# A change to a kernel

A Trainium2 kernel in Tile for eight cores. Each change is traced through the code before it is run; then its result is given, and at the end why.

## The inputs

From the reference program:

~~~python
D_MODEL = 2048
BATCH = 1
SEQ = 256
DEPTH = 1
SGU_GROUPS = 8
SGU_WIDTH = 1024
SGU_GROUP_DIM = SGU_WIDTH // SGU_GROUPS
CHUNK = 128
DIFF_HEADS = 8
DIFF_HEAD_DIM = 64
DIFF_V_DIM = 2 * DIFF_HEAD_DIM
DIFF_QK_WIDTH = DIFF_HEADS * 2 * DIFF_HEAD_DIM
DIFF_WIDTH = DIFF_HEADS * DIFF_V_DIM
Q_BLOCK = 128
N_BRANCHES = 2
IN_COLS = 2 * SGU_WIDTH + 2 * DIFF_QK_WIDTH + DIFF_WIDTH + N_BRANCHES * D_MODEL
N_GROUPS = 4
EXPERTS_PER_GROUP = 4
N_EXPERTS = N_GROUPS * EXPERTS_PER_GROUP
EXPERT_FF = 512
TOP_K_IN_GROUP = 2
RMS_EPS = 1e-6
LN_EPS = 1e-5
kernel_name = "hybrid_sgu_diffattn_hmoe_encoder"
_drawn_inputs = setup_float32
def setup_float32(seed: int = 0) -> dict:
    key = jax.random.key(0)
    ks = jax.random.split(key, 24)
    f32 = jnp.float32
    def nrm(k, shape, scale):
        return jax.random.normal(k, shape, f32) * scale
    L, D = DEPTH, D_MODEL
    return {
        "x": nrm(ks[0], (BATCH, SEQ, D), 1.0),
        "norm1_g": 1.0 + nrm(ks[1], (L, D), 0.02),
        "w_in": nrm(ks[2], (L, D, IN_COLS), D ** -0.5),
        "b_gate": nrm(ks[3], (L, N_BRANCHES, D), 0.02),
        "sgu_ln_g": 1.0 + nrm(ks[4], (L, SGU_WIDTH), 0.02),
        "sgu_ln_b": nrm(ks[5], (L, SGU_WIDTH), 0.02),
        "sgu_w": nrm(ks[6], (L, SGU_GROUPS, CHUNK, CHUNK), CHUNK ** -0.5),
        "sgu_b": 1.0 + nrm(ks[7], (L, SGU_GROUPS, CHUNK), 0.02),
        "lam_q1": nrm(ks[8], (L, DIFF_HEAD_DIM), 0.1),
        "lam_k1": nrm(ks[9], (L, DIFF_HEAD_DIM), 0.1),
        "lam_q2": nrm(ks[10], (L, DIFF_HEAD_DIM), 0.1),
        "lam_k2": nrm(ks[11], (L, DIFF_HEAD_DIM), 0.1),
        "diff_norm_g": 1.0 + nrm(ks[12], (L, DIFF_V_DIM), 0.02),
        "w_proj_a": nrm(ks[13], (L, SGU_WIDTH, D), SGU_WIDTH ** -0.5),
        "w_proj_b": nrm(ks[14], (L, DIFF_WIDTH, D), DIFF_WIDTH ** -0.5),
        "w_out": nrm(ks[15], (L, D, D), D ** -0.5),
        "norm2_g": 1.0 + nrm(ks[16], (L, D), 0.02),
        "router_g_w": nrm(ks[17], (L, D, N_GROUPS), D ** -0.5),
        "router_g_b": nrm(ks[18], (L, N_GROUPS), 0.01),
        "router_e_w": nrm(ks[19], (L, D, N_EXPERTS), D ** -0.5),
        "router_e_b": nrm(ks[20], (L, N_EXPERTS), 0.01),
        "w1": nrm(ks[21], (L, N_EXPERTS, D, EXPERT_FF), D ** -0.5),
        "w3": nrm(ks[22], (L, N_EXPERTS, D, EXPERT_FF), D ** -0.5),
        "w2": nrm(ks[23], (L, N_EXPERTS, EXPERT_FF, D), EXPERT_FF ** -0.5),
        "final_g": 1.0 + nrm(jax.random.fold_in(key, 99), (D,), 0.02),
    }
def setup_float32(seed=0):
    import zlib
    import numpy as np
    out = dict(_drawn_inputs(seed))
    spreads = {}
    factors = {'b_gate': 5.726,
     'sgu_ln_g': 25.725,
     'sgu_ln_b': 25.371,
     'sgu_b': 23.414,
     'lam_k1': 12.298,
     'lam_q2': 4.567,
     'diff_norm_g': 24.237,
     'router_g_b': 23.279,
     'router_e_b': 42.534,
     'final_g': 8.104,
     'norm2_g': 8.0}
    for name, (base, spread) in spreads.items():
        noise = np.random.default_rng([zlib.crc32(name.encode()), seed]).standard_normal(out[name].shape)
        drawn = base * np.exp(spread * noise) if base else spread * noise
        out[name] = __import__('jax').numpy.asarray(drawn.astype(out[name].dtype))
    for name, factor in factors.items():
        out[name] = (out[name] * factor).astype(out[name].dtype)
    return out
def setup_inputs():
    return {k: jnp.asarray(v).astype(jnp.bfloat16) for k, v in setup_float32(0).items()}
~~~

## The kernel

This version passes the check below.

~~~python
import concourse.bass as bass
from concourse import mybir
from concourse import masks
from concourse.libnrt import PhysicalAddress, get_dma_mask_from_physical, logical_to_physical_core_id
ALL = ("core_a", "core_b", "hbm")
def input_shard_spec():
    return {
        "b_gate": (None, None, ALL),
        "sgu_ln_g": (None, ALL),
        "sgu_ln_b": (None, ALL),
        "sgu_w": (None, ALL, None, None),
        "sgu_b": (None, ALL, None),
        "w_proj_a": (None, None, ALL),
        "w_proj_b": (None, None, ALL),
        "w_out": (None, None, ALL),
        "norm2_g": (None, ALL),
        "router_g_w": (None, ALL, None),
        "router_e_w": (None, ALL, None),
        "w1": (None, None, None, ("core_a", "core_b")),
        "w3": (None, None, None, ("core_a", "core_b")),
        "w2": (None, None, None, ALL),
        "final_g": (ALL,),
    }
def kernel(tc, ins, outs):
    nc = tc.nc
    A = mybir.AluOpType
    F = mybir.ActivationFunctionType
    X = mybir.AxisListType.X
    bf, f16, f32, i32 = mybir.dt.bfloat16, mybir.dt.float16, mybir.dt.float32, mybir.dt.int32
    V, S, P, T, SY = nc.vector, nc.scalar, nc.gpsimd, nc.tensor, nc.sync
    out = outs[0]
    def ts(o, i, s1, o0, s2=None, o1=None, eng=None):
        if s2 is None:
            (eng or V).tensor_scalar(o, i, s1, None, o0)
        else:
            (eng or V).tensor_scalar(o, i, s1, s2, o0, o1)
    def tt(o, a, b, op, eng=None):
        return (eng or V).tensor_tensor(o, a, b, op)
    def stt(o, a, s, b, o0, o1, eng=None):
        return (eng or V).scalar_tensor_tensor(o, a, s, b, o0, o1)
    def act(o, i, func=F.Copy, **kw):
        return S.activation(o, i, func, **kw)
    with tc.sbuf_pool(name="rx", bufs=1) as rx, tc.sbuf_pool(name="w", bufs=1) as wp, \
            tc.sbuf_pool(name="sm", bufs=1) as sm, tc.psum_pool(name="ps", bufs=1) as pp:
        p1 = tc.sbuf_pool(name="p1", bufs=1)
        p1_ = p1.__enter__()
        def w8(shape, dt, name):
            return wp.tile(shape, dt, name=name, tag="w8", bufs=12)
        def mmt(name):
            return pp.tile([128, 512], f32, name=name, tag="mm", bufs=6)
        def tpt(shape, dt, name):
            return pp.tile(shape, dt, name=name, tag="tp", bufs=2)
        st_all = rx.tile([128, 8, 4], f32, name="st_all")
        a_all = rx.tile([128, 8, 2, 256], bf, name="a_all")
        b_all = rx.tile([128, 8, 2, 256], bf, name="b_all")
        m_all0 = [rx.tile([128, 8, 2, 128], bf, name=f"m_all0{h}") for h in range(2)]
        m_all1 = [rx.tile([128, 8, 2, 128], bf, name=f"m_all1{h}") for h in range(2)]
        lg_all = rx.tile([128, 8, 42], f32, name="lg_all")
        xg_all = [rx.tile([128, 8, 256], bf, name=f"xg_all{h}") for h in range(2)]
        hid_all = [[rx.tile([128, 8, 256], bf, name=f"hid_all{s}{pr}") for pr in range(2)] for s in range(2)]
        fin_all = [rx.tile([128, 8, 128], f32, name=f"fin_all{h}") for h in range(2)]
        fss_all = rx.tile([128, 8, 2], f32, name="fss_all")
        shared = [t[:] for t in (st_all, a_all, b_all, m_all0[0], m_all0[1], m_all1[0], m_all1[1], lg_all, xg_all[0], xg_all[1],
                                 hid_all[0][0], hid_all[0][1], hid_all[1][0], hid_all[1][1], fin_all[0], fin_all[1], fss_all)]
        with tc.collective(replica_groups=[list(range(8))], shared_outs=shared, sems=22) as cc:
            sems = list(cc.sems)
            def gather(i, dst, src, pat="R p f -> S p R f"):
                inc = cc.remote_dma_broadcast_einops(dst, src, remote_sem=sems[i], repeat=pat)
                cc.wait_inc(sems[i], inc, acquire=[dst])
            wq = []
            def emit_w(n, after=None):
                for _ in range(min(n, len(wq))):
                    load(*wq.pop(0), after=after)
                    after = None
            def exchange(i, dst, src):
                engines = set()
                for arm in tc.SwitchCoreId([mybir.EngineType.Pool], n=512):
                    there = logical_to_physical_core_id(arm.logical ^ 1, arm.node_id_4, trn_type="TRN2")
                    mask = get_dma_mask_from_physical(arm.pa.phys, there)
                    to = PhysicalAddress.from_phys(there, node_id=arm.node_id_4)
                    engines.add(bin(mask).count("1"))
                    cc.remote_dma(dst, src, remote_sem=sems[i], pid=to.pnc, routing_id=to.rid, dma_engine_mask=mask)
                assert len(engines) == 1
                cc.wait_inc(sems[i], engines.pop(), acquire=[dst])
            order = tc.manual_schedule()
            order.__enter__()
            junk = sm.tile([128, 512], bf, name="junk")
            V.memset(junk[:], 0.0)
            act(junk[:, 0:1], junk[:, 0:1], F.Tanh)
            def keep_warm(n):
                p = mmt("pwarm")
                for _ in range(n):
                    T.matmul(p[:], lhsT=junk[:, 0:128], rhs=junk[:], start=True, stop=True)
            DEPTH = [3]
            queued = []
            def load(dst, src, after=None):
                d = SY.dma_start(out=dst, in_=src)
                for prev in ([queued[-DEPTH[0]]] if len(queued) >= DEPTH[0] else []) + ([after] if after is not None else []):
                    tc.add_manual_dep(d.ins, prev.ins.name, mybir.DependencyInfo(
                        mybir.DependencyClass.Sync, mybir.DependencyReason.DATA), reason="load queue depth")
                queued.append(d)
                return d
            pid = SY.partition_id()
            rows = p1_.tile([32, 128], bf, name="rows")
            V.memset(rows[:], 0.0)
            half, cpair = pid % 2, (pid // 2) * 256
            xt = w8([128, 2, 2048], bf, "xt")
            xsrc = ins["x"][0].rearrange("(h t) d -> t h d", t=128)
            winh = ins["w_in"][0].rearrange("(e k p) n -> p e k n", e=2, p=128)
            def wsrc(e, ks, col):
                return winh[:, bass.ds(half if e == 0 else 1 - half, 1), ks, col].rearrange("p e k n -> p (e k) n")
            def xload(j):
                e = half if j < 2 else 1 - half
                load(xt[:, :, j * 512:(j + 1) * 512], xsrc[:, :, bass.ds(e * 1024 + (j % 2) * 512, 512)])
            qk = w8([128, 2, 8, 256], bf, "qk")
            g1r = p1_.tile([16, 128], bf, name="g1r")
            spid = S.partition_id()
            g1s = ins["norm1_g"][0, :].rearrange("(e k p) -> k e p", e=2, p=128)
            for e in range(2):
                S.dma_start(out=g1r[8 * e:8 * e + 8, :].unsqueeze(1), in_=g1s[:, bass.ds(spid % 2 if e == 0 else 1 - spid % 2, 1), :])
            for j in range(2):
                ks = slice(4 * j, 4 * j + 4)
                xload(j)
                load(qk[:, 0, ks], wsrc(0, ks, bass.ds(cpair + 2048, 256)))
            for j in range(2):
                ks = slice(4 * j, 4 * j + 4)
                load(qk[:, 1, ks], wsrc(0, ks, bass.ds(cpair + 3072, 256)))
            vv = w8([128, 8, 2, 256], bf, "vv")
            for j in range(2):
                ks = slice(4 * j, 4 * j + 4)
                xload(2 + j)
                load(vv[:, ks, 0, :], wsrc(0, ks, bass.ds(cpair + 1024, 256)))
                load(vv[:, ks, 1, :], wsrc(0, ks, bass.ds(cpair + 4096, 256)))
            hhi = w8([128, 16, 256], f16, "hhi")
            hlo = w8([128, 8, 256], f16, "hlo")
            wu = wp.tile([128, 8, 256], bf, name="wu", tag="w4", bufs=3)
            for j in range(2):
                ks = slice(4 * j, 4 * j + 4)
                load(wu[:, ks], wsrc(0, ks, bass.ds(cpair, 256)))
            wg = [w8([128, 16, 256], bf, f"wg{b}") for b in range(2)]
            for b in range(2):
                for j in range(4):
                    ks = slice(4 * (j % 2), 4 * (j % 2) + 4)
                    load(wg[b][:, 4 * j:4 * j + 4], wsrc(j // 2, ks, bass.ds(pid * 256 + 5120 + 2048 * b, 256)))
            wo = w8([128, 8, 2, 256], bf, "wo")
            wa = wp.tile([128, 8, 256], bf, name="wa", tag="w4", bufs=3)
            wb = wp.tile([128, 8, 256], bf, name="wb", tag="w4", bufs=3)
            for w, n in ((wa, "w_proj_a"), (wb, "w_proj_b")):
                for j in range(2):
                    rs = slice(4 * j, 4 * j + 4)
                    load(w[:, rs], ins[n][0].rearrange("(r p) n -> p r n", p=128)[:, rs])
            for j in range(4):
                rs = slice(2 * j, 2 * j + 2)
                load(wo[:, rs], ins["w_out"][0].rearrange("(r m p) n -> p r m n", p=128, m=2)[:, rs])
            xs = sm.tile([128, 2, 256], bf, name="xs")
            load(xs[:], xsrc[:, :, bass.ds(pid * 256, 256)])
            idf = sm.tile([128, 128], f32, name="idf")
            masks.make_identity(nc, idf[:])
            idb = sm.tile([128, 128], bf, name="idb")
            V.tensor_copy(idb[:], idf[:])
            P.dma_start(out=rows[16:18, :], in_=ins["norm2_g"][0, :].rearrange("(k p) -> k p", p=128))
            P.dma_start(out=rows[18:22, :], in_=ins["b_gate"][0].rearrange("b (k p) -> (b k) p", p=128))
            P.dma_start(out=rows[22:23, :], in_=ins["diff_norm_g"][:, :])
            sw = p1_.tile([128, 128], bf, name="sw")
            P.dma_start(out=sw[:], in_=ins["sgu_w"][0, 0])
            dist = p1_.tile([128, 2, 256], f32, name="dist", tag="t2", bufs=2)
            P.iota(dist[:], pattern=[[-128, 2], [1, 256]], base=0, channel_multiplier=-1, allow_small_or_imprecise_dtypes=True)
            lamt = p1_.tile([128, 4, 64], bf, name="lamt")
            for i, n in enumerate(("lam_q1", "lam_k1", "lam_q2", "lam_k2")):
                P.dma_start(out=lamt[:, i, :], in_=ins[n][0, :].partition_broadcast(128))
            lng = p1_.tile([128, 2, 128], bf, name="lng")
            P.dma_start(out=lng[:, 0, :], in_=ins["sgu_ln_g"][0, :].partition_broadcast(128))
            P.dma_start(out=lng[:, 1, :], in_=ins["sgu_ln_b"][0, :].partition_broadcast(128))
            sbr = p1_.tile([1, 128], bf, name="sbr")
            P.dma_start(out=sbr[:], in_=ins["sgu_b"][0, :, :])
            onef = sm.tile([128, 128], f32, name="onef")
            V.memset(onef[:], 1.0)
            oneb = sm.tile([128, 128], bf, name="oneb")
            V.memset(oneb[:], 1.0)
            sgn = sm.tile([128, 2, 4], f32, name="sgn")
            base = sm.tile([128, 2, 4], f32, name="base")
            for g in range(4):
                V.memset(sgn[:, :, g:g + 1], 1.0 if g % 2 == 0 else -1.0)
                V.memset(base[:, :, g:g + 1], (0.0, 255.0, 256.0, 511.0)[g])
            nhalf = sm.tile([128, 2], f32, name="nhalf")
            V.memset(nhalf[:], -0.5)
            slopes = sm.tile([128, 8], f32, name="slopes")
            for h in range(8):
                V.memset(slopes[:, h:h + 1], -(2.0 ** -(h + 1)))
            vpid = V.partition_id()
            slope = sm.tile([128, 1], f32, name="slope")
            V.tensor_copy(slope[:], slopes[:, bass.ds(vpid, 1)])
            albi = p1_.tile([128, 2, 256], bf, name="albi")
            cols = sm.tile([128, 32], f32, name="cols")
            ssx = sm.tile([128, 2], f32, name="ssx")
            xbn = sm.tile([128, 2, 6], f32, name="xbn")
            xmv = sm.tile([128, 2], f32, name="xmv")
            vhalf, shalf = vpid % 2, spid % 2
            f32v = lambda t: t[:].rearrange("p a b -> p (a b)").bitcast(f32)
            def sv(t, o, n):
                v = t[:].rearrange("p a b -> p (a b)")
                return (v if t.dtype == f32 else v.bitcast(f32))[:, o:o + n]
            qrecv, krecv, vrecv, urecv = f32v(hid_all[0][0])[:, 0:258], f32v(hid_all[0][1])[:, 0:256], f32v(hid_all[1][0])[:, 0:512], \
                f32v(hid_all[1][1])[:, 0:256]
            qsend = lg_all[:].rearrange("p a b -> p (a b)")[:, 0:258]
            ksend, vsend = f32v(xg_all[0])[:, 0:256], f32v(xg_all[1])[:, 0:512]
            usend = fin_all[0][:].rearrange("p a b -> p (a b)")[:, 0:256]
            keep_warm(7)
            ptr = mmt("ptr")
            ptb = ptr[:, 0:16].bitcast(bf)
            T.transpose(ptb[:, 0:16], g1r[:], idb[0:16, 0:16])
            V.tensor_copy(cols[:, 0:16], ptb[:, 0:16])
            def xpose(j):
                tps = []
                for e in range(2):
                    if j % 2:
                        tps.append(tpt([128, 2, 256], bf, f"tp{j}{e}"))
                    else:
                        t = mmt(f"tp{j}{e}")
                        tps.append(t[:, 0:256].bitcast(bf).rearrange("p (k f) -> p k f", k=2))
                tp = [tps[kk % 2][:, kk // 2, :] for kk in range(4)]
                for kk in range(4):
                    for h in range(2):
                        T.transpose(tp[kk][:, h * 128:(h + 1) * 128], xt[:, h, (4 * j + kk) * 128:(4 * j + kk + 1) * 128], idb[:])
                for kk in range(4):
                    k = 4 * j + kk
                    act(hhi[:, k, :], tp[kk], F.Copy, scale=cols[:, k:k + 1])
                    if j < 2:
                        stt(hlo[:, k, :], tp[kk], cols[:, k:k + 1], hhi[:, k, :], A.mult, A.subtract)
                if j < 2:
                    act(junk[:], xt[:, 0, j * 512:(j + 1) * 512], F.Square, accum_out=ssx[:, j:j + 1])
            def chproj(p, w, k0=0, k1=8):
                for k in range(k0, k1):
                    for j, hx in enumerate((hhi, hlo)):
                        for e in range(2):
                            T.matmul(p[:, e * 256:(e + 1) * 256], lhsT=w[:, k, e * 128:(e + 1) * 128], rhs=hx[:, k, :],
                                     start=k == 0 and j == 0 and e == 0, stop=k == 7 and j == 1, skip_group_check=True)
            pq = mmt("pq")
            xpose(0)
            xpose(1)
            for j in range(2):
                V.bn_stats(xbn[:, j, :], xt[:, 1, j * 512:(j + 1) * 512])
            chproj(pq, qk[:, 0])
            V.tensor_reduce(qsend[:, 256:257], ssx[:], X, A.add)
            V.bn_aggr(xmv[:], xbn[:])
            tt(xmv[:, 0:1], xmv[:, 0:1], xmv[:, 0:1], A.mult)
            tt(xmv[:, 0:1], xmv[:, 0:1], xmv[:, 1:2], A.add)
            ts(qsend[:, 257:258], xmv[:, 0:1], 1024.0, A.mult)
            act(qsend[:, 0:256], pq[:, bass.ds((1 - shalf) * 256, 256)], F.Copy, scale=0.125)
            exchange(15, qrecv, qsend)
            qT = p1_.tile([128, 256], f32, name="qT", tag="t1", bufs=2)
            kT = p1_.tile([128, 256], f32, name="kT", tag="t1", bufs=2)
            xpose(2)
            pk = mmt("pk")
            chproj(pk, qk[:, 1])
            rstd = sm.tile([128, 2], f32, name="rstd")
            tt(rstd[:], qsend[:, 256:258], qrecv[:, 256:258], A.add)
            ts(rstd[:], rstd[:], 1.0 / 2048, A.mult, 1e-6, A.add)
            tt(rstd[:], rstd[:], nhalf[:], A.pow, eng=P)
            stt(qT[:], pq[:, bass.ds(vhalf * 256, 256)], 0.125, qrecv[:, 0:256], A.mult, A.add)
            diag = sv(fin_all[0], 256, 256).rearrange("p (h f) -> p h f", h=2)
            for h in range(2):
                ts(diag[:, h, :], idf[:], rstd[:, h:h + 1], A.mult)
            upper = sm.tile([128, 128], bf, name="upper")
            masks.make_upper_triangular(nc, upper[:], val=1.0, diag=False)
            jcol = sm.tile([128, 4], f32, name="jcol")
            P.iota(jcol[:], pattern=[[128, 4]], base=0, channel_multiplier=1, allow_small_or_imprecise_dtypes=True)
            act(ksend, pk[:, bass.ds((1 - shalf) * 256, 256)])
            exchange(16, krecv, ksend)
            xpose(3)
            ptr2 = mmt("ptr2")
            ptb2 = ptr2[:, 0:16].bitcast(bf)
            T.transpose(ptb2[:, 0:32], rows[:], idb[0:32, 0:32])
            V.tensor_copy(cols[:, 16:23], ptb2[:, 16:23])
            prb = mmt("prb")
            T.matmul(prb[:, 0:256], lhsT=onef[:], rhs=diag[:], start=True, stop=True)
            rbd = p1_.tile([128, 256], f32, name="rbd")
            V.tensor_copy(rbd[:], prb[:, 0:256])
            swt_ps = ptr2[:, 64:128].bitcast(bf)
            T.transpose(swt_ps, sw[:], idb[:])
            swt = p1_.tile([128, 128], f32, name="swt")
            V.tensor_copy(swt[:], swt_ps)
            tt(qT[:], qT[:], rbd[:], A.mult)
            tt(kT[:], pk[:, bass.ds(vhalf * 256, 256)], krecv, A.add)
            tt(kT[:], kT[:], rbd[:], A.mult)
            stt(dist[:], dist[:], -1.0, dist[:], A.mult, A.max)
            ts(albi[:], dist[:], slope[:], A.mult)
            lamp = sv(hid_all[1][0], 512, 128).rearrange("p (a b) -> p a b", a=2)
            tt(lamp, lamt[:, 0::2, :], lamt[:, 1::2, :], A.mult)
            lams = sm.tile([128, 2], f32, name="lams")
            V.tensor_reduce(lams[:], lamp, X, A.add)
            act(lams[:], lams[:], F.Exp)
            nlam = sm.tile([128, 1], f32, name="nlam")
            stt(nlam[:], lams[:, 1:2], -0.2, lams[:, 0:1], A.add, A.subtract)
            bgh = sm.tile([128, 4], f32, name="bgh")
            ts(bgh[:], cols[:, 18:22], 0.5, A.mult)
            dgc = sm.tile([128, 1], f32, name="dgc")
            ts(dgc[:], cols[:, 22:23], 0.4, A.mult)
            vab = sv(hid_all[0][0], 512, 512).rearrange("p (h i c) -> p h i c", h=2, i=2)
            vs4 = vsend.rearrange("p (h i c) -> p h i c", h=2, i=2)
            vr4 = vrecv.rearrange("p (h i c) -> p h i c", h=2, i=2)
            def vproj(h):
                pv = mmt(f"pv{h}")
                for k in range(8):
                    for i, hx in enumerate((hhi, hlo)):
                        T.matmul(pv[:], lhsT=hx[:, k, h * 128:(h + 1) * 128], rhs=vv[:, k, :, :],
                                 start=k == 0 and i == 0, stop=k == 7 and i == 1)
                pv4 = pv[:].rearrange("p (i e c) -> p i e c", i=2, e=2)
                act(vs4[:, h].unsqueeze(2), pv4[:, :, bass.ds(1 - shalf, 1), :], F.Copy, scale=rstd[:, h:h + 1])
                exchange((17, 19)[h], vrecv[:, h * 256:(h + 1) * 256], vsend[:, h * 256:(h + 1) * 256])
                return pv4
            def vsum(h, pv4):
                stt(vab[:, h].unsqueeze(2), pv4[:, :, bass.ds(vhalf, 1), :], rstd[:, h:h + 1], vr4[:, h].unsqueeze(2), A.mult, A.add)
            def gelu2(o, x, q):
                act(q, x, F.Square)
                ts(q, q, 0.044715, A.mult, 1.0, A.add)
                tt(q, q, x, A.mult)
                act(q, q, F.Tanh, scale=0.7978845608028654)
                stt(o, q, 1.0, x, A.add, A.mult)
            pv0 = vproj(0)
            rbc = sm.tile([128, 20], bf, name="rbc")
            P.dma_start(out=rbc[:, 0:4], in_=ins["router_g_b"][0, :].partition_broadcast(128))
            P.dma_start(out=rbc[:, 4:20], in_=ins["router_e_b"][0, :].partition_broadcast(128))
            rw = sm.tile([128, 2, 20], bf, name="rw")
            P.dma_start(out=rw[:, :, 0:4], in_=ins["router_g_w"][0].rearrange("(m p) n -> p m n", p=128))
            P.dma_start(out=rw[:, :, 4:20], in_=ins["router_e_w"][0].rearrange("(m p) n -> p m n", p=128))
            fg = sm.tile([128, 256], bf, name="fg")
            P.dma_start(out=fg[:], in_=ins["final_g"][:].partition_broadcast(128))
            psc = [mmt(f"psc{m}") for m in range(2)]
            for m in range(2):
                for h in range(2):
                    T.matmul(psc[m][:, h * 256:(h + 1) * 256], lhsT=idb[:], rhs=albi[:, h, :], start=True, stop=False)
                    T.matmul(psc[m][:, h * 256:(h + 1) * 256], lhsT=qT[64 * m:64 * m + 64, h * 128:(h + 1) * 128],
                             rhs=kT[64 * m:64 * m + 64, :], start=False, stop=True)
            nmx = sm.tile([128, 2, 2], f32, name="nmx")
            ssm = sm.tile([128, 2, 2], f32, name="ssm")
            ex = p1_.tile([128, 2, 2, 256], f32, name="ex", tag="t4")
            wt = p1_.tile([128, 2, 256], f32, name="wt", tag="t2", bufs=2)
            for m in range(2):
                V.tensor_reduce(nmx[:, m, :], psc[m][:].rearrange("p (h k) -> p h k", h=2), X, A.max, negate=True)
                for h in range(2):
                    act(ex[:, m, h, :], psc[m][:, h * 256:(h + 1) * 256], F.Exp, bias=nmx[:, m, h:h + 1],
                        accum_out=ssm[:, m, h:h + 1])
            vsum(0, pv0)
            for m in range(2):
                V.reciprocal(ssm[:, m, :], ssm[:, m, :])
            tt(ssm[:, 1, :], ssm[:, 1, :], nlam[:].to_broadcast([128, 2]), A.mult)
            for h in range(2):
                ts(ex[:, 1, h, :], ex[:, 1, h, :], ssm[:, 1, h:h + 1], A.mult)
                stt(wt[:, h, :], ex[:, 0, h, :], ssm[:, 0, h:h + 1], ex[:, 1, h, :], A.mult, A.add)
            gv = p1_.tile([128, 2, 128], f32, name="gv")
            st = sm.tile([128, 2, 2], f32, name="st")
            bnv = sm.tile([128, 2, 6], f32, name="bnv")
            def sgu_stats(h):
                gelu2(gv[:, h, :], vab[:, h, 0, :], sv(hid_all[0][1], 256 + 128 * h, 128))
                V.bn_stats(bnv[:, h, :], gv[:, h, :])
                return V.bn_aggr(st[:, h, :], bnv[:, h, :])
            sgu_stats(0)
            pv1 = vproj(1)
            wts = p1_.tile([128, 2, 256], f32, name="wts", tag="t2", bufs=2)
            wtp = mmt("wtp")
            for kh in range(2):
                for h in range(2):
                    T.transpose(wtp[:, kh * 256 + h * 128:kh * 256 + (h + 1) * 128], wt[:, h, kh * 128:(kh + 1) * 128], idf[:])
            V.tensor_copy(wts[:, 0, :], wtp[:, 0:256])
            act(wts[:, 1, :], wtp[:, 256:512])
            vsum(1, pv1)
            pu = mmt("pu")
            chproj(pu, wu, 0, 4)
            po = mmt("po")
            for h in range(2):
                for kh in range(2):
                    T.matmul(po[:, h * 128:(h + 1) * 128], lhsT=wts[:, kh, h * 128:(h + 1) * 128], rhs=vab[:, kh, 1, :],
                             start=kh == 0, stop=kh == 1)
            chproj(pu, wu, 4, 8)
            w1t, w3t, w2t = [], [], []
            for lst, n in ((w1t, "w1"), (w3t, "w3")):
                for g in range(4):
                    lst.append(w8([128, 2, 16, 128], bf, f"{n}_{g}"))
            for g in range(4):
                for n, lst in (("w1", w1t), ("w3", w3t)):
                    for j in range(2):
                        src = ins[n][0, bass.ds(pid % 2 + (4 * g + 2 * j), 1)].rearrange("e (p k) f -> p (e k) f", k=16)
                        for kk in range(2):
                            wq.append((lst[g][:, j, 8 * kk:8 * kk + 8], src[:, 8 * kk:8 * kk + 8]))
            for g in range(4):
                w2t.append(w8([128, 4, 4, 256], bf, f"w2_{g}"))
                for e in range(4):
                    wq.append((w2t[g][:, e], ins["w2"][0, 4 * g + e].rearrange("(q f) d -> f q d", f=128)))
            DEPTH[0] = 4
            emit_w(3)
            st_done = sgu_stats(1)
            emit_w(2, after=st_done)
            osq = sv(hid_all[1][1], 512, 256).rearrange("p (h f) -> p h f", h=2)
            orr = sm.tile([128, 2], f32, name="orr")
            for h in range(2):
                act(osq[:, h, :], po[:, h * 128:(h + 1) * 128], F.Square, accum_out=orr[:, h:h + 1])
            ts(orr[:], orr[:], 1.0 / 128, A.mult, 1e-6, A.add)
            gather(0, st_all[:], st[:].rearrange("p a b -> p (a b)"))
            tt(orr[:], orr[:], nhalf[:], A.pow, eng=P)
            act(usend, pu[:, bass.ds((1 - shalf) * 256, 256)])
            exchange(18, urecv, usend)
            ob = sv(hid_all[1][1], 768, 256).rearrange("p (h f) -> p h f", h=2)
            for h in range(2):
                ts(ob[:, h, :], po[:, h * 128:(h + 1) * 128], orr[:, h:h + 1], A.mult)
            def gate(b, m, p=None, k0=0, k1=16):
                p = p or mmt(f"pg{b}{m}")
                for k in range(k0, k1):
                    T.matmul(p[:, 0:256], lhsT=wg[b][:, k, m * 128:(m + 1) * 128], rhs=hhi[:, k, :],
                             start=k == 0, stop=k == 15)
                return p
            stv = st_all[:].rearrange("p r (h c) -> p h c r", h=2)
            mv = sm.tile([128, 2, 2], f32, name="mv")
            V.tensor_reduce(mv[:], stv, X, A.add)
            ts(mv[:], mv[:], 0.125, A.mult)
            dm = sm.tile([128, 2, 8], f32, name="dm")
            vs = sm.tile([128, 2], f32, name="vs")
            for h in range(2):
                ts(dm[:, h, :], stv[:, h, 0, :], mv[:, h, 0:1], A.subtract)
            tt(dm[:], dm[:], dm[:], A.mult)
            V.tensor_reduce(vs[:], dm[:], X, A.add)
            stt(vs[:], vs[:], 0.125, mv[:, :, 1], A.mult, A.add)
            ts(vs[:], vs[:], 4e-5, A.add)
            tt(vs[:], vs[:], nhalf[:], A.pow, eng=P)
            pbt = mmt("pbt")
            for h in range(2):
                T.transpose(pbt[:, h * 128:(h + 1) * 128], ob[:, h, :], idf[:])
            bT = p1_.tile([128, 2, 256], bf, name="bT")
            act(bT[:, 0, :], pbt[:, 0:256], F.Copy, scale=dgc[:])
            b_done = stt(bT[:, 1, :], pbt[:, 0:256], dgc[:], bT[:, 0, :], A.mult, A.subtract)
            gather(1, b_all[:], bT[:], "R p h f -> S p R h f")
            emit_w(6, after=b_done)
            gt = p1_.tile([128, 2, 2, 256], f32, name="gt")
            def gate_fin(p, b, m):
                tt(gt[:, b, m, :], p[:, 0:256], rbd[:], A.mult)
                act(gt[:, b, m, :], gt[:, b, m, :], F.Tanh, scale=0.5, bias=bgh[:, 2 * b + m:2 * b + m + 1])
            pg00 = gate(0, 0)
            pg10 = gate(1, 0)
            uT = sv(hid_all[0][1], 768, 256)
            gu = p1_.tile([128, 256], f32, name="gu")
            gq = sv(hid_all[0][1], 512, 256)
            tt(uT, pu[:, bass.ds(vhalf * 256, 256)], urecv, A.add)
            tt(uT, uT, rbd[:], A.mult)
            act(gq, uT, F.Square)
            vl = p1_.tile([128, 2, 128], f32, name="vl")
            for h in range(2):
                ts(vl[:, h, :], gv[:, h, :], mv[:, h, 0:1], A.subtract, vs[:, h:h + 1], A.mult)
            ts(gq, gq, 0.044715, A.mult, 1.0, A.add)
            tt(gq, gq, uT, A.mult)
            act(gq, gq, F.Tanh, scale=0.7978845608028654)
            tt(vl[:], vl[:], lng[:, 0:1, :].to_broadcast([128, 2, 128]), A.mult)
            tt(vl[:], vl[:], lng[:, 1:2, :].to_broadcast([128, 2, 128]), A.add)
            stt(gu[:], gq, 1.0, uT, A.add, A.mult)
            pg01 = gate(0, 1, None, 0, 8)
            pmx = mmt("pmx")
            for h in range(2):
                T.matmul(pmx[:, h * 128:(h + 1) * 128], lhsT=vl[:, h, :], rhs=swt[:], start=True, stop=False)
                T.matmul(pmx[:, h * 128:(h + 1) * 128], lhsT=oneb[0:1, :], rhs=sbr[:], start=False, stop=True)
            aF = sv(hid_all[1][1], 256, 256)
            stt(aF, gu[:], 0.25, pmx[:, 0:256], A.mult, A.mult)
            aT = p1_.tile([128, 2, 256], bf, name="aT")
            act(aT[:, 0, :], aF)
            a_done = tt(aT[:, 1, :], aF, aT[:, 0, :], A.subtract)
            gather(2, a_all[:], aT[:], "R p h f -> S p R h f")
            emit_w(7, after=a_done)
            gate_fin(pg00, 0, 0)
            gate_fin(pg10, 1, 0)
            gate(0, 1, pg01, 8, 16)
            gate_fin(pg01, 0, 1)
            pg11 = gate(1, 1)
            gate_fin(pg11, 1, 1)
            def proj(all_, w, m):
                p = mmt(f"pp{m}")
                n = 0
                for r in range(8):
                    for i in range(2):
                        T.matmul(p[:, 0:256], lhsT=w[:, r, m * 128:(m + 1) * 128], rhs=all_[:, r, i, :],
                                 start=n == 0, stop=n == 15)
                        n += 1
                return p
            mg = p1_.tile([128, 2, 2, 256], f32, name="mg", tag="t4")
            mT = p1_.tile([128, 2, 2, 2, 128], bf, name="mT")
            def merge(m, ppa):
                for h in range(2):
                    hs = slice(h * 128, h * 128 + 128)
                    stt(mg[:, m, 0, hs], gt[:, 0, m, hs], 1.0, ppa[:, hs], A.add, A.mult)
                    tt(mg[:, m, 0, hs], mg[:, m, 0, hs], mg[:, m, 1, hs], A.add)
                    act(mT[:, m, h, 0, :], mg[:, m, 0, hs])
                    last = tt(mT[:, m, h, 1, :], mg[:, m, 0, hs], mT[:, m, h, 0, :], A.subtract)
                    gather((3, 4, 11, 14)[2 * m + h], (m_all0, m_all1)[m][h][:], mT[:, m, h], "R p h f -> S p R h f")
                return last
            for m in range(2):
                ppb = proj(b_all, wb, m)
                stt(mg[:, m, 1, :], gt[:, 1, m, :], 1.0, ppb[:, 0:256], A.add, A.mult)
                emit_w((1, 7)[m], after=merge(m, proj(a_all, wa, m)))
            px = [mmt(f"px{mo}") for mo in range(2)]
            p1.__exit__(None, None, None)
            p2 = tc.sbuf_pool(name="p2", bufs=1)
            p2_ = p2.__enter__()
            io512 = p2_.tile([128, 512], f16, name="io512")
            P.iota(io512[:], pattern=[[1, 512]], base=0, channel_multiplier=0, allow_small_or_imprecise_dtypes=True)
            x1b = p2_.tile([128, 2, 256], bf, name="x1b")
            xsq = p2_.tile([128, 2, 256], bf, name="xsq")
            xg = p2_.tile([128, 2, 2, 256], bf, name="xg")
            plg = mmt("plg")
            ptx = tpt([128, 2, 256], bf, "ptx")
            lg = p2_.tile([128, 2, 21], f32, name="lg")
            xgt = p2_.tile([128, 2, 256], bf, name="xgt")
            dps = [mmt(f"dps{i}") for i in range(2)]
            for p in dps:
                V.memset(p[:], 0.0)
            def px_part(m, h, mo):
                hs = slice(h * 128, (h + 1) * 128)
                for r in range(8):
                    for i in range(2):
                        T.matmul(px[mo][:, hs], lhsT=wo[:, r, m, mo * 128:(mo + 1) * 128], rhs=(m_all0, m_all1)[m][h][:, r, i, :],
                                 start=m == 0 and h == 0 and r == 0 and i == 0, stop=m == 1 and h == 1 and r == 7 and i == 1,
                                 skip_group_check=True)
            def px_fin(h, mo):
                hs = slice(h * 128, (h + 1) * 128)
                act(xg[:, mo, 0, hs], px[mo][:, hs], F.Copy, scale=cols[:, 16 + mo:17 + mo])
                stt(xg[:, mo, 1, hs], px[mo][:, hs], cols[:, 16 + mo:17 + mo], xg[:, mo, 0, hs], A.mult, A.subtract)
                act(xsq[:, mo, hs], px[mo][:, hs], F.Square)
            def router(h):
                hs = slice(h * 128, (h + 1) * 128)
                for mo in range(2):
                    T.transpose(ptx[:, h, mo * 128:(mo + 1) * 128], xg[:, mo, 0, hs], idb[:])
                n = 0
                for mo in range(2):
                    for i in range(2):
                        T.matmul(plg[:, h * 32:h * 32 + 20], lhsT=xg[:, mo, i, hs], rhs=rw[:, mo, :], start=n == 0, stop=n == 3)
                        n += 1
                for mo in range(2):
                    T.matmul(plg[:, h * 32 + 20:h * 32 + 21], lhsT=xsq[:, mo, hs], rhs=oneb[:, 0:1], start=mo == 0, stop=mo == 1)
                if h == 1:
                    V.tensor_copy(lg[:], plg[:, 0:64].rearrange("p (h c) -> p h c", h=2)[:, :, 0:21])
                    gather(5, lg_all[:], lg[:].rearrange("p a b -> p (a b)"))
                last = act(xgt[:, h, :], ptx[:, h, :])
                gather((6, 10)[h], xg_all[h][:], xgt[:, h, :])
                return last
            for h in range(2):
                for mo in range(2):
                    px_part(0, h, mo)
            for mo in range(2):
                for h in range(2):
                    T.matmul(px[mo][:, h * 128:(h + 1) * 128], lhsT=xs[:, h, mo * 128:(mo + 1) * 128], rhs=idb[:],
                             start=False, stop=False, skip_group_check=True)
            px_part(1, 0, 0)
            px_fin(0, 0)
            px_part(1, 0, 1)
            px_fin(0, 1)
            px_part(1, 1, 0)
            px_fin(1, 0)
            router(0)
            px_part(1, 1, 1)
            px_fin(1, 1)
            emit_w(99, after=router(1))
            for mo in range(2):
                act(x1b[:, mo, :], px[mo][:, 0:256])
            keep_warm(15)
            xv = [m_all0[h][:].rearrange("t r i f -> t (r i f)").rearrange("t (k c) -> t k c", k=16) for h in range(2)]
            for h in range(2):
                act(xv[h].rearrange("t k (r q) -> t k r q", r=8), xg_all[h][:].rearrange("t r (q k) -> t k r q", k=16))
            dps += [mmt(f"dps{i}") for i in (2, 3)]
            pu0 = mmt("pu0")
            lr = p2_.tile([128, 2, 21], f32, name="lr")
            V.tensor_reduce(lr[:], lg_all[:].rearrange("p r (h c) -> p h c r", h=2), X, A.add)
            r2 = p2_.tile([128, 2], f32, name="r2")
            ts(r2[:], lr[:, :, 20], 1.0 / 2048, A.mult, 1e-6, A.add)
            tt(r2[:], r2[:], nhalf[:], A.pow, eng=P)
            V.memset(dps[2][:], 0.0)
            for p in (dps[3], pu0):
                act(p[:].rearrange("p (r c) -> p r c", r=4), onef[:].unsqueeze(1).to_broadcast([128, 4, 128]), F.Copy, scale=0.0)
            lo = p2_.tile([128, 2, 20], f32, name="lo")
            for h in range(2):
                stt(lo[:, h, :], lr[:, h, 0:20], r2[:, h:h + 1], rbc[:], A.mult, A.add)
            gmx = p2_.tile([128, 2], f32, name="gmx")
            V.tensor_reduce(gmx[:], lo[:, :, 0:4], X, A.max)
            oh = p2_.tile([128, 2, 4], bf, name="oh")
            tt(oh[:], lo[:, :, 0:4], gmx[:].unsqueeze(2).to_broadcast([128, 2, 4]), A.is_equal)
            prk = mmt("prk")
            T.matmul(prk[:, 0:4], lhsT=upper[:], rhs=oh[:, 0, :], start=True, stop=True)
            T.matmul(prk[:, 4:8], lhsT=oneb[:], rhs=oh[:, 0, :], start=True, stop=False)
            T.matmul(prk[:, 4:8], lhsT=upper[:], rhs=oh[:, 1, :], start=False, stop=True)
            T.matmul(prk[:, 8:12], lhsT=oneb[:], rhs=oh[:, 0, :], start=True, stop=False)
            T.matmul(prk[:, 8:12], lhsT=oneb[:], rhs=oh[:, 1, :], start=False, stop=True)
            keep_warm(6)
            cnt = p2_.tile([1, 4], i32, name="cnt")
            slot = p2_.tile([128, 2], f32, name="slot")
            sv = p2_.tile([128, 2, 4], f32, name="sv")
            tt(sv[:], prk[:, 0:8].rearrange("p (h g) -> p h g", h=2), sgn[:], A.mult)
            ts(cnt[:], prk[0:1, 8:12], 1.0, A.max)
            tt(sv[:], sv[:], base[:], A.add)
            tt(sv[:], sv[:], oh[:], A.mult)
            V.tensor_reduce(slot[:], sv[:], X, A.add)
            pr_ = m_all1[0][:].rearrange("p r i f -> p (r i f)")[:, 0:1024].rearrange("p (h f) -> p h f", h=2)
            p01 = m_all1[0][:].rearrange("p r i f -> p (r i f)")[:, 1024:2048].rearrange("p (h f) -> p h f", h=2)
            cx = m_all1[1][:].rearrange("p r i f -> p (r i f)").bitcast(f32).rearrange("p (h f) -> p h f", h=2)
            for h in range(2):
                ts(pr_[:, h, :], io512[:], slot[:, h:h + 1], A.is_equal, r2[:, h:h + 1], A.mult)
            regs = [T.alloc_register(f"cnt{g}") for g in range(4)]
            T.reg_load(regs, cnt[0:1, 0:4])
            srs = [T.shape_register(g) for g in range(4)]
            for g in range(4):
                T.move_shape([srs[g]], [[(1 if g % 2 == 0 else -1, regs[g])]])
            def reg(ap, g):
                if g % 2:
                    ap = ap[:, ::-1]
                return ap.shape_from_register(srs[g])
            def sp(name, sh, dt=f32):
                return p2_.tile(sh, dt, name=name)
            ge, esg, es = sp("ge", [128, 2, 4]), sp("esg", [128, 2, 4, 4]), sp("es", [128, 2, 4])
            m1, m2, gw, d21, w1w = (sp(n, [128, 2]) for n in ("m1", "m2", "gw", "d21", "w1w"))
            k1, k2, e2 = (sp(n, [128, 2, 4]) for n in ("k1", "k2", "e2"))
            cw, cwx = sp("cw", [128, 2, 4], f16), sp("cwx", [128, 2, 2, 128], f16)
            b4 = lambda t: t[:].unsqueeze(2).to_broadcast([128, 2, 4])
            t2, es2 = sp("t2", [128, 2, 2]), sp("es2", [128, 2, 2, 4])
            oneh = sp("oneh", [128, 128], f16)
            P.memset(oneh[:], 1.0)
            mone = sp("mone", [128, 2])
            V.memset(mone[:], -1.0)
            dslot = sp("dslot", [128, 2, 128], f16)
            for h in range(2):
                ts(dslot[:, h, :], idf[:], slot[:, h:h + 1], A.mult)
            for h in range(2):
                ts(p01[:, h, :], io512[:], slot[:, h:h + 1], A.is_equal)
            ppid = P.partition_id()
            def pt(o, a, b, op):
                tt(o, a, b, op, eng=P)
            pt(esg[:], lo[:, :, 4:20].rearrange("p h (g e) -> p h g e", g=4), oh[:].unsqueeze(3).to_broadcast([128, 2, 4, 4]), A.mult)
            pt(es2[:], esg[:, :, 0:2], esg[:, :, 2:4], A.add)
            pt(es[:], es2[:, :, 0], es2[:, :, 1], A.add)
            pt(ge[:], lo[:, :, 0:4], b4(gmx), A.subtract)
            def combine_e2():
                ts(e2[:], k1[:], -1e30, A.mult, eng=P)
                pt(e2[:], e2[:], es[:], A.add)
            def combine_rest():
                pt(t2[:], ge[:, :, 0:2], ge[:, :, 2:4], A.add)
                pt(gw[:], t2[:, :, 0], t2[:, :, 1], A.add)
                ts(w1w[:], d21[:], 1.0, A.add, eng=P)
                pt(w1w[:], w1w[:], gw[:], A.mult)
                pt(w1w[:], w1w[:], mone[:], A.pow)
                ts(w1w[:], w1w[:], 0.5, A.mult, eng=P)
                pt(d21[:], d21[:], w1w[:], A.mult)
                pt(k1[:], k1[:], b4(w1w), A.mult)
                pt(k2[:], k2[:], b4(d21), A.mult)
                pt(cw[:], k1[:], k2[:], A.add)
                P.tensor_copy(cwx[:], cw[:].rearrange("p h (j b) -> p h j b", b=2)[:, :, :, bass.ds(ppid % 2, 1)].to_broadcast([128, 2, 2, 128]))
            xd = [t[:].rearrange("p r i f -> p (r i) f") for t in (a_all, b_all)]
            def dispatch(k):
                p = dps[k % 4]
                for h in range(2):
                    for g in range(4):
                        s = g // 2
                        T.matmul(reg(p[:, 256 * s:256 * s + 256], g), lhsT=xv[h][:, k], rhs=reg(pr_[:, h, 256 * s:256 * s + 256], g),
                                 start=h == 0 and g == 0, stop=h == 1, skip_group_check=True)
                V.tensor_copy(xd[0][:, k, :], p[:, 0:256])
                act(xd[1][:, k, :], p[:, 256:512])
            def up_mm(p, s, pr, k, shared=False):
                for g in (2 * s, 2 * s + 1):
                    for i, w in enumerate((w1t, w3t)):
                        T.matmul(reg(p[:, 256 * i:256 * i + 256], g), lhsT=w[g][:, pr, k, :], rhs=reg(xd[s][:, k, :], g),
                                 start=k == 0 and g == 2 * s and i == 0, stop=k == 15, skip_group_check=True)
            hid = [[p2_.tile([128, 256], bf, name=f"hid{s}{pr}") for pr in range(2)] for s in range(2)]
            def up_fin(p, s, pr):
                th = p2_.tile([128, 256], f32, name="th", tag="th", bufs=2)
                bc = p2_.tile([128, 256], f32, name="bc", tag="bc", bufs=2)
                act(th[:], p[:, 0:256], F.Tanh, scale=0.5)
                tt(bc[:], p[:, 256:512], cx[:, pr, 256 * s:256 * s + 256], A.mult)
                stt(th[:], th[:], 1.0, p[:, 0:256], A.add, A.mult)
                tt(hid[s][pr][:], th[:], bc[:], A.mult)
                gather((7, 8, 12, 13)[2 * s + pr], hid_all[s][pr][:], hid[s][pr][:])
            LAG = 2
            for k in range(16 + LAG):
                if k < 16:
                    dispatch(k)
                if k == 2:
                    V.tensor_reduce(m1[:], es[:], X, A.max)
                if k == 3:
                    tt(k1[:], es[:], b4(m1), A.is_equal)
                    combine_e2()
                if k == 4:
                    psl = tpt([128, 512], f32, "psl")
                    T.matmul(psl[:, 0:256], lhsT=oneh[:], rhs=dslot[:], start=True, stop=True)
                    slb = p2_.tile([128, 256], f16, name="slb")
                    act(slb[:], psl[:, 0:256])
                if k == 5:
                    act(ge[:], ge[:], F.Exp)
                if k == 6:
                    V.tensor_reduce(m2[:], e2[:], X, A.max)
                if k == 7:
                    tt(d21[:], m2[:], m1[:], A.subtract)
                    tt(k2[:], e2[:], b4(m2), A.is_equal)
                    act(d21[:], d21[:], F.Exp)
                    combine_rest()
                if k >= LAG:
                    up_mm(pu0, 0, 0, k - LAG)
            pT = p2_.tile([128, 4, 256], bf, name="pT")
            for b in range(4):
                ts(pT[:, b, :], slb[:], jcol[:, b:b + 1], A.is_equal, eng=P)
            for pr in range(2):
                p = tpt([128, 512], f32, "pc1") if pr else mmt("pc0")
                for h in range(2):
                    T.matmul(p[:], lhsT=cwx[:, h, pr, :], rhs=p01[:, h, :], start=h == 0, stop=h == 1)
                act(cx[:, pr, :], p[:])
            up_fin(pu0, 0, 0)
            for k in range(16):
                up_mm(dps[0], 0, 1, k)
            up_fin(dps[0], 0, 1)
            for pr in range(2):
                for k in range(16):
                    up_mm(dps[1 + pr], 1, pr, k)
                up_fin(dps[1 + pr], 1, pr)
            pf = [mmt(f"pf{h}") for h in range(2)]
            for h in range(2):
                for mo in range(2):
                    T.matmul(pf[h][:, mo * 128:(mo + 1) * 128], lhsT=x1b[:, mo, h * 128:(h + 1) * 128], rhs=idb[:],
                             start=mo == 0, stop=False)
            yT = p2_.tile([128, 2, 2, 256], bf, name="yT")
            yj = p2_.tile([128, 4, 256], bf, name="yj")
            def down(s_, pr):
                p = (dps[3], pu0)[s_]
                for mo in range(2):
                    for g in (2 * s_, 2 * s_ + 1):
                        for r in range(8):
                            T.matmul(reg(p[:, 256 * mo:256 * mo + 256], g), lhsT=w2t[g][:, 2 * pr + r % 2, r // 2, mo * 128:(mo + 1) * 128],
                                     rhs=reg(hid_all[s_][pr][:, r, :], g),
                                     start=pr == 0 and mo == 0 and g == 2 * s_ and r == 0, stop=pr == 1 and r == 7, skip_group_check=True)
            def unsort(s_):
                p = (dps[3], pu0)[s_]
                act(yT[:, s_, 0, :], p[:, 0:256])
                V.tensor_copy(yT[:, s_, 1, :], p[:, 256:512])
                pt_ = tpt([128, 2, 256], bf, f"pty{s_}")
                for j in range(2):
                    for mo in range(2):
                        T.transpose(pt_[:, j, mo * 128:(mo + 1) * 128], yT[:, s_, mo, j * 128:(j + 1) * 128], idb[:])
                V.tensor_copy(yj[:, 2 * s_, :], pt_[:, 0, :])
                act(yj[:, 2 * s_ + 1, :], pt_[:, 1, :])
            def unsort_add(s_):
                for h in range(2):
                    for j in range(2):
                        T.matmul(pf[h][:, 0:256], lhsT=pT[:, 2 * s_ + j, h * 128:(h + 1) * 128], rhs=yj[:, 2 * s_ + j, :],
                                 start=False, stop=s_ == 1 and j == 1)
            down(0, 0)
            down(0, 1)
            down(1, 0)
            unsort(0)
            down(1, 1)
            unsort_add(0)
            unsort(1)
            unsort_add(1)
            fin = p2_.tile([128, 256], f32, name="fin")
            fsst = p2_.tile([128, 2], f32, name="fsst")
            fss = fsst[:]
            finb = fin[:].bitcast(bf)
            for h in range(2):
                act(junk[:, 0:256], pf[h][:, 0:256], F.Square, accum_out=fss[:, h:h + 1])
                tt(finb[:, h * 256:(h + 1) * 256], pf[h][:, 0:256], fg[:], A.mult)
            gather(20, fss_all[:], fss)
            gather(9, fin_all[0][:], fin[:, 0:128])
            gather(21, fin_all[1][:], fin[:, 128:256])
            rf = p2_.tile([128, 2], f32, name="rf")
            V.tensor_reduce(rf[:], fss_all[:].rearrange("p r h -> p h r"), X, A.add)
            ts(rf[:], rf[:], 1.0 / 2048, A.mult, 1e-6, A.add)
            tt(rf[:], rf[:], nhalf[:], A.pow, eng=P)
            ot = [a_all[:].rearrange("p r i f -> p (r i f)")[:, 2048 * h:2048 * h + 2048].rearrange("p (r f) -> p r f", r=8) for h in range(2)]
            ov = out[0].rearrange("(h t) (r d) -> t h r d", t=128, r=8)
            for h, r, eng in ((0, 0, V), (0, 4, S), (1, 0, V), (1, 4, V)):
                src = fin_all[h][:, r:r + 4].bitcast(bf)
                dst = ot[h][:, r:r + 4]
                if eng is V:
                    ts(dst, src, rf[:, h:h + 1], A.mult)
                else:
                    act(dst, src, F.Copy, scale=rf[:, h:h + 1])
                (SY if eng is V else S).dma_start(out=ov[:, h, r:r + 4], in_=dst)
            order.__exit__(None, None, None)
            p2.__exit__(None, None, None)
~~~

## The check

Each version is built for the chip and then run in the instruction-level simulator with its race detector on. The run must end, and the outputs must be finite and agree with the reference within bounds. A version can fail by a data race, a semaphore race, a deadlock, NaN or inf, wrong values, a read of memory that it has not written, or a refusal by the build. The simulator fills memory that was never written with NaN and refuses most reads of bytes that still belong to an earlier tile. Tile gives a tile its slot at its first write; tiles of one tag take their slots in the order in which the code first writes them, while other ready work may be reordered; a deadlock over slots is found when the kernel is built.

## Change 1, to the kernel above

~~~diff
--- before.py
+++ after.py
@@ -718,24 +718,24 @@
                              start=mo == 0, stop=False)
             yT = p2_.tile([128, 2, 2, 256], bf, name="yT")
             yj = p2_.tile([128, 4, 256], bf, name="yj")
+            pd = [[dps[3][:, 0:256], dps[2][:, 0:256]], [pu0[:, 0:256], dps[1][:, 0:256]]]
             def down(s_, pr):
-                p = (dps[3], pu0)[s_]
                 for mo in range(2):
                     for g in (2 * s_, 2 * s_ + 1):
                         for r in range(8):
-                            T.matmul(reg(p[:, 256 * mo:256 * mo + 256], g), lhsT=w2t[g][:, 2 * pr + r % 2, r // 2, mo * 128:(mo + 1) * 128],
+                            T.matmul(reg(pd[s_][mo], g), lhsT=w2t[g][:, 2 * pr + r % 2, r // 2, mo * 128:(mo + 1) * 128],
                                      rhs=reg(hid_all[s_][pr][:, r, :], g),
-                                     start=pr == 0 and mo == 0 and g == 2 * s_ and r == 0, stop=pr == 1 and r == 7, skip_group_check=True)
+                                     start=pr == 0 and g == 2 * s_ and r == 0, stop=pr == 1 and r == 7,
+                                     skip_group_check=True)
             def unsort(s_):
-                p = (dps[3], pu0)[s_]
-                act(yT[:, s_, 0, :], p[:, 0:256])
-                V.tensor_copy(yT[:, s_, 1, :], p[:, 256:512])
-                pt_ = tpt([128, 2, 256], bf, f"pty{s_}")
-                for j in range(2):
-                    for mo in range(2):
-                        T.transpose(pt_[:, j, mo * 128:(mo + 1) * 128], yT[:, s_, mo, j * 128:(j + 1) * 128], idb[:])
-                V.tensor_copy(yj[:, 2 * s_, :], pt_[:, 0, :])
-                act(yj[:, 2 * s_ + 1, :], pt_[:, 1, :])
+                act(yT[:, s_, 0, :], pd[s_][0])
+                V.tensor_copy(yT[:, s_, 1, :], pd[s_][1])
+                pj = [tpt([128, 256], bf, f"pty{s_}{j}")[:] for j in range(2)]
+                for mo in range(2):
+                    for j in range(2):
+                        T.transpose(pj[j][:, mo * 128:(mo + 1) * 128], yT[:, s_, mo, j * 128:(j + 1) * 128], idb[:])
+                V.tensor_copy(yj[:, 2 * s_, :], pj[0])
+                act(yj[:, 2 * s_ + 1, :], pj[1])
             def unsort_add(s_):
                 for h in range(2):
                     for j in range(2):
@@ -755,7 +755,7 @@
             finb = fin[:].bitcast(bf)
             for h in range(2):
                 act(junk[:, 0:256], pf[h][:, 0:256], F.Square, accum_out=fss[:, h:h + 1])
-                tt(finb[:, h * 256:(h + 1) * 256], pf[h][:, 0:256], fg[:], A.mult)
+                tt(finb[:, (1 - h) * 256:(2 - h) * 256], pf[1 - h][:, 0:256], fg[:], A.mult)
             gather(20, fss_all[:], fss)
             gather(9, fin_all[0][:], fin[:, 0:128])
             gather(21, fin_all[1][:], fin[:, 128:256])
@@ -765,13 +765,13 @@
             tt(rf[:], rf[:], nhalf[:], A.pow, eng=P)
             ot = [a_all[:].rearrange("p r i f -> p (r i f)")[:, 2048 * h:2048 * h + 2048].rearrange("p (r f) -> p r f", r=8) for h in range(2)]
             ov = out[0].rearrange("(h t) (r d) -> t h r d", t=128, r=8)
-            for h, r, eng in ((0, 0, V), (0, 4, S), (1, 0, V), (1, 4, V)):
-                src = fin_all[h][:, r:r + 4].bitcast(bf)
-                dst = ot[h][:, r:r + 4]
+            for h, r, n, eng in ((0, 0, 2, V), (0, 2, 4, V), (0, 6, 2, S), (1, 0, 4, V), (1, 4, 4, V)):
+                src = fin_all[h][:, r:r + n].bitcast(bf)
+                dst = ot[h][:, r:r + n]
                 if eng is V:
                     ts(dst, src, rf[:, h:h + 1], A.mult)
                 else:
                     act(dst, src, F.Copy, scale=rf[:, h:h + 1])
-                (SY if eng is V else S).dma_start(out=ov[:, h, r:r + 4], in_=dst)
+                (SY if eng is V else S).dma_start(out=ov[:, h, r:r + n], in_=dst)
             order.__exit__(None, None, None)
             p2.__exit__(None, None, None)
~~~

### Trace

1. The diff by hunk.
   - `pd` is new: four 256-column views of `dps[3]`, `dps[2]`, `pu0` and `dps[1]`, all f32 PSUM tiles of tag "mm" (bufs=6).
   - `down` writes `pd[s_][mo]`, and its `start` loses `mo == 0`.
   - `unsort` reads `pd[s_][0]` on ScalarE and `pd[s_][1]` on VectorE. One "tp" tile becomes two `[128, 256]` bf tiles per call, and the loop order becomes mo outer, j inner.
   - In the final scaling, `tt` takes `1 - h` where `act` takes `h`.
   - The output loop has five pieces of n = 2, 4, 2, 4, 4 instead of four of 4.

2. "mm" slots. Question: do `dps[1]` and `dps[2]`, now live until `unsort`, starve `pf`? At the dispatch loop, `dps[0..3]` and `pu0` hold five banks. The sixth passes through `prk`, the second `pwarm` and then `pc0`. `pf0` and `pf1` are first written after the last `up_mm`, before any `down`. By then `pc0` has its only reader, `act(cx[:, pr, :], p[:])`, and `dps[0]` has its last readers in `up_fin(dps[0], 0, 1)`. Both were issued earlier and depend on nothing later. The live set is therefore dps[1], dps[2], dps[3], pu0, pf0, pf1: six of six. No "mm" tile is requested afterwards. Strict rotation cannot be the slot rule, since `dps[0]`, `dps[1]`, `px0`, `px1`, `plg`, `pwarm` fill six and `dps[2]` would then land on the live `dps[0]`; slots come from a free pool. The slots suffice exactly.

3. "tp" slots. Two banks. `psl` was read at k=4 and `pc1` by the `cx` copy, so both are free before `unsort(0)`. First writes go mo=0,j=0 to `pty00`, then mo=0,j=1 to `pty01`. `unsort(1)` needs the slots again. `pty00` is released by `V.tensor_copy(yj[:, 2 * s_, :], pj[0])` and `pty01` by `act(yj[:, 2 * s_ + 1, :], pj[1])`, both in `unsort(0)`, waiting only on `unsort(0)`'s four transposes. No cycle arises. PSUM stays at 6 + 2 = 8 banks.

4. Accumulation bits. Question: does the added `start` at mo=1 erase a live sum? The Trainium skill's PSUM page says a first matmul clears the bits of the whole 2 KiB bank on the quadrants written, not the data. For s_=0, pr=0: mo=0, g=0, r=0 starts in the bank of `dps[3]`; mo=1, g=0, r=0 starts in that of `dps[2]`. These are different banks. In each, r=1..7 of g=0 add; g=1, r=0 meets clear bits at the reversed end and overwrites; r=1..7 add. `down(0, 1)` has pr=1, hence no start, and adds. The last, g=1, r=7, carries stop. For s_=1 the banks are `pu0` and `dps[1]`, with g=2 first. `down(1, 0)` stands between `down(0, 1)` and `unsort(0)` but touches neither s_=0 bank. Keeping only the mo=0 start would have left set bits in the new banks, so the changed condition fits.

5. Who used those banks before? `dps[2]` was the accumulator of `up_mm(dps[2], 1, 1, k)`, read by `up_fin` as `p[:, 0:256]` and `p[:, 256:512]`. `down(0, 0)` at mo=1 overwrites columns 0:256, so it must follow these reads. They are ScalarE and VectorE reads issued earlier, tracked on the same tile, and the dependency supplies the semaphore. `dps[1]` was read in `up_fin(dps[1], 1, 0)`, earlier still. Those reads depend only on work issued earlier, such as prior matmuls and `cx`, so the wait ends.

6. Columns that no matmul writes. With cnt0 and cnt1 summing below 256, columns cnt0 to 255−cnt1 of `dps[2]` keep old data, and `V.tensor_copy(yT[:, s_, 1, :], pd[s_][1])` reads all 256. Are they unwritten memory? `for p in dps: V.memset(p[:], 0.0)` covers `dps[1]`, and `V.memset(dps[2][:], 0.0)` covers `dps[2]`; the later contents are dispatch sums and group-2/3 up projections. All are finite. After transposition such a column is a slot row of `yj`. In `unsort_add` it meets `pT`, built by `A.is_equal` of token slots with `jcol`; a slot without a token has an all-zero row, and zero times finite adds zero. Previously `pu0` carried similar leftovers from `up_mm(pu0, 0, 0, ...)`. The stale data does not reach the output.

7. Views and operands. `pd[s_][mo]` is a 256-column AP, so `ap[:, ::-1]` and `shape_from_register` see the shape `p[:, 256 * mo:256 * mo + 256]` had. The VectorE copy has one PSUM input and an SBUF output. Transposes write bf16 into bf16 PSUM tiles, 128 unit-step columns at byte 0 or 256: aligned pairs throughout.

8. Data placement in `unsort`. `pj[j][:, mo*128:...]` receives `yT[:, s_, mo, j*128:...]`, the same mapping as `pt_[:, j, ...]`. `yj[:, 2 * s_]` gets j=0 and `yj[:, 2 * s_ + 1]` gets j=1. Both copies come after all four transposes, and neither reads a bank being written.

9. Final scaling. h=0: ScalarE squares `pf[0]`; VectorE writes `finb[:, 256:512]` from `pf[1]`. h=1: ScalarE squares `pf[1]`; VectorE writes `finb[:, 0:256]` from `pf[0]`. Both halves are written exactly once with their own h. `gather(9)` sends `fin[:, 0:128]`, which is bf columns 0:256, and `gather(21)` the rest, both after the loop. On each bank the readers alternate between engines; Tile serializes same-bank pairs of two engines.

10. Output. h=0 takes r 0..1, 2..5, 6..7; h=1 takes 0..3, 4..7. All sixteen r blocks appear once. `src`, `dst` and `ov[:, h, r:r + n]` are each `[128, n, 256]`: 128 f32 columns bitcast to 256 bf. The DMAs write disjoint DRAM and each reads only its own `dst`, with its producer's wait generated. `ot` aliases `a_all`, whose readers in `up_mm` precede `unsort`; that tracking is unchanged.

11. Weighing. No semaphore index or gather count is altered. The riskiest new access is the mo=1 `down` matmul into `dps[2]` and `dps[1]`. The per-bank `start=pr == 0 and g == 2 * s_ and r == 0` closes its sums, and the six-of-six count closes its space. Remaining doubt lies in the slot allocator having no spare bank. The forecast is a pass.

Verdict before the run: it passes the check (chance of passing: 91 in 100).

### Result

The version passed the check.

## Why change 1 passed

A near version deadlocked:

~~~text
concourse.bass_interp.DeadlockException: Deadlock detected!
Tile pf1_4216 (needed by I-4219, InstMatmult from kernel.py::717) is waiting for a slot of tag 'mm' of pool 'ps' (bufs=6); all of that tag's slots are held by dps0_3423, dps1_3424, dps2_3638, dps3_3639, pf0_4215, pu0_3640.
If the tiles on a line above must be live at the same time, raise bufs= for their tag or give some of them another tag.
Core 0, ins I-4220, InstMatmult from kernel.py::717 deadlocked waiting for instruction I-4219, InstMatmult from kernel.py::717 to start in instruction I-4220
[cut]
~~~

From that version to this one (the hunks that bear on the fault; one other is left out):

~~~diff
--- before.py
+++ after.py
@@ -719,6 +719,5 @@
             yT = p2_.tile([128, 2, 2, 256], bf, name="yT")
             yj = p2_.tile([128, 4, 256], bf, name="yj")
-            pd = [[dps[3][:, 0:256], dps[3][:, 256:512]], [pu0[:, 0:256], dps[0][:, 0:256]]]
-            pty = [None, [dps[1 + j][:, 0:128].bitcast(bf) for j in range(2)]]
+            pd = [[dps[3][:, 0:256], dps[2][:, 0:256]], [pu0[:, 0:256], dps[1][:, 0:256]]]
             def down(s_, pr):
                 for mo in range(2):
@@ -727,14 +726,10 @@
                             T.matmul(reg(pd[s_][mo], g), lhsT=w2t[g][:, 2 * pr + r % 2, r // 2, mo * 128:(mo + 1) * 128],
                                      rhs=reg(hid_all[s_][pr][:, r, :], g),
-                                     start=pr == 0 and (mo == 0 or s_ == 1) and g == 2 * s_ and r == 0, stop=pr == 1 and r == 7,
+                                     start=pr == 0 and g == 2 * s_ and r == 0, stop=pr == 1 and r == 7,
                                      skip_group_check=True)
             def unsort(s_):
                 act(yT[:, s_, 0, :], pd[s_][0])
                 V.tensor_copy(yT[:, s_, 1, :], pd[s_][1])
-                if s_ == 0:
-                    pt_ = tpt([128, 2, 256], bf, "pty0")
-                    pj = [pt_[:, j, :] for j in range(2)]
-                else:
-                    pj = pty[1]
+                pj = [tpt([128, 256], bf, f"pty{s_}{j}")[:] for j in range(2)]
                 for mo in range(2):
                     for j in range(2):
~~~

The easiest place to break was tag `mm`, with `bufs=6`. `down` now accumulates in four banks, `dps[3]`, `dps[2]`, `pu0` and `dps[1]`, and all four must stay live beside `pf0` and `pf1`. That is exactly six slots.

It fits because, of `dps[0]` to `dps[3]` and `pu0`, `pd` reuses all but `dps[0]`, whose last readers are in `up_fin(dps[0], 0, 1)`, before the `pf` matmuls. `pc0` is also read before them.

The near version's `pd` named `dps[0][:, 0:256]`, and its `pty` named `dps[1 + j]` for both j. All of `dps[0]` to `dps[3]` and `pu0` then had uses after the `pf` matmuls, and `pf0` took the sixth slot. The message lists those six holders while `pf1` waits. Their later users stand behind the `pf1` matmul in TensorE's order, so no release could come: seven live tiles for six slots. The rule comes from the message: a first write waits until one of its tag's slots is released.

The sums also hold. By the Trainium skill's PSUM page a first matmul clears the bits of its whole bank, and each of the four banks now gets exactly one such start, before its other `down` matmuls. The transposes of each `unsort` call go to two `tp` tiles, which fill that tag's two slots: in `unsort(0)` after `psl` and `pc1` are read, in `unsort(1)` after the copies of `unsort(0)`.

On a chip. No chip run of this version is shown, and a pass in the simulator leaves that open.

The trace in hindsight. The forecast was right. Step 2 decided it by counting the live set as "dps[1], dps[2], dps[3], pu0, pf0, pf1: six of six" and showing `dps[0]` and `pc0` released first; the near run confirms that a seventh live tile stops the build. Steps 3 and 4 close the `tp` slots and the added starts.

No step that carries the verdict is false. One label in step 2 is off: the `pwarm` after `prk` comes from `keep_warm(6)`, the third call and not the second, which leaves the count as it was.

The pass settles the doubt in step 11 over an allocator with no spare bank, and the reads of stale columns in step 6, as far as the simulator goes. Step 2's free-pool rule was inferred from the order of tile writes rather than read from the allocator; the holders named in the message agree with it.

To carry over. When a change gives an existing PSUM tile a later use, count the tiles of its tag that are live at each later first write, including those whose last reader has moved behind it, against `bufs`. Then check that each bank and quadrant newly used for accumulation gets a start on the first matmul issued there, or (trn2 only) a memset to 0 first and no start on any matmul.
